# A change to a kernel

A Trainium2 kernel in raw Bass. Each change is traced through the code before it is run; then its result is given, and at the end why.

## The inputs

From the reference program:

~~~python
D_MODEL = 1024
BATCH = 1
SEQ = 128
DEPTH = 1
DEC_BATCH = 1
DEC_SEQ = 512
PAST_LEN = 128
GRID_W = 64
SSD_EXPAND = 2
SSD_D_INNER = SSD_EXPAND * D_MODEL
SSD_HEADDIM = 64
SSD_HEADS = SSD_D_INNER // SSD_HEADDIM
SSD_GROUPS = 8
D_STATE = 128
CONV_W = 5
CHUNK = 128
XBC_DIM = SSD_D_INNER + 2 * SSD_GROUPS * D_STATE
N_HEADS = 16
N_KV_HEADS = 4
HEAD_DIM = D_MODEL // N_HEADS
Q_BLOCK = 128
ROPE_THETA = 10000.0
N_KEYS = 128
N_EXPERTS = N_KEYS * N_KEYS
PEER_HEADS = 8
PEER_TOPK = 16
PEER_DQ = 256
TOK_BLOCK = 128
EPS = 1e-6
IN_SIZES = (SSD_D_INNER, XBC_DIM, SSD_HEADS, SSD_HEADS, N_HEADS * HEAD_DIM,
            N_KV_HEADS * HEAD_DIM, N_KV_HEADS * HEAD_DIM, D_MODEL, D_MODEL)
IN_DIM = SSD_D_INNER + XBC_DIM + 2 * SSD_HEADS + N_HEADS * HEAD_DIM + 2 * N_KV_HEADS * HEAD_DIM + 2 * D_MODEL
kernel_name = "hybrid_ssd_gqa_peer_diffusion_step"
~~~

The reference program's inputs, by name, type and shape:

~~~text
x_prompt: float32 [1, 128, 1024]
x_sample: float32 [1, 512, 1024]
cache_k: float32 [1, 1, 128, 4, 64]
cache_v: float32 [1, 1, 128, 4, 64]
state_ssm_fwd: float32 [1, 1, 32, 64, 128]
state_ssm_bwd: float32 [1, 1, 32, 64, 128]
c: float32 [1, 1024]
c_ctx: float32 [1024]
w_ada: float32 [1, 1024, 6144]
b_ada: float32 [1, 6144]
norm1_w: float32 [1, 1024]
norm2_w: float32 [1, 1024]
w_in: float32 [1, 1024, 9792]
conv_w: float32 [1, 5, 4096]
conv_b: float32 [1, 4096]
a_log_f: float32 [1, 32]
a_log_b: float32 [1, 32]
dt_bias_f: float32 [1, 32]
dt_bias_b: float32 [1, 32]
d_skip: float32 [1, 32]
ssd_norm_w: float32 [1, 2048]
w_ssd_out: float32 [1, 2048, 1024]
q_norm_w: float32 [1, 64]
k_norm_w: float32 [1, 64]
w_attn_out: float32 [1, 1024, 1024]
w_o: float32 [1, 1024, 1024]
w_pq: float32 [1, 1024, 2048]
peer_keys: float32 [1, 8, 2, 128, 128]
peer_u: float32 [1, 16384, 1024]
peer_v: float32 [1, 16384, 1024]
final_norm_w: float32 [1024]
~~~

## The kernel

This version passes the check below. Parts that the changes do not touch are left out, as marked.

~~~python
from contextlib import ExitStack
import concourse.bass as bass
from concourse import mybir
F32 = mybir.dt.float32
F32R = mybir.dt.float32r
U32 = mybir.dt.uint32
BF16 = mybir.dt.bfloat16
ALU = mybir.AluOpType
ACT = mybir.ActivationFunctionType
AX = mybir.AxisListType
P = 128
D = 1024
KD = D // P
T = 640
NT = T // P
# ... lines 16 to 18 left out
HEADS, HP, NS, GROUPS = 32, 64, 128, 8
# ... lines 20 to 23 left out
PH, TOPK, NKEYS = 8, 16, 128
SLOTS = PH * TOPK
NTS = 2
TS = NTS * P
TD = T - TS
NTD = NT - NTS
RING = 8
# ... lines 31 to 63 left out
        self.nc, self.K = nc, K
    def load(self, sp, n, slot):
        K = self.K
# ... lines 67 to 71 left out
        K = self.K
# ... lines 73 to 77 left out
        K = self.K
# ... lines 79 to 82 left out
        K = self.K
# ... lines 84 to 86 left out
        K = self.K
# ... lines 88 to 93 left out
def mm3(nc, out, lhs, rhs, first, last):
# ... lines 95 to 97 left out
    return nc.tensor.matmul(out, ll, rh, start=False, stop=last)
def phase_modulate(nc, K, ctx):
    S = Stream(nc, K)
    sem = K.phase_semaphores(ctx)
    sb = lambda n, s, d=F32: ctx.enter_context(nc.sbuf_tensor(n, s, d))
# ... lines 103 to 199 left out
    def _(dve):
# ... lines 201 to 216 left out
        for b in range(2):
            nc.vector.tensor_tensor(modc[:, 8 * b:8 * b + 8, :].rearrange("p (j h) c -> p j h c", h=2),
                                    ps_col[:, 2 * b:2 * b + 2, :].rearrange("p h (j x) -> p j h x", j=4)[:, :, :, 0:2],
                                    b_col[:, 8 * b:8 * b + 8].rearrange("p (j h) -> p j h", h=2).unsqueeze(3).to_broadcast([P, 4, 2, 2]),
# ... lines 221 to 234 left out
    K.x_turned, K.ada_taken, K.steps_split, K.steps_moved, K.lows_done = xT_done, ada_used, dtw_lo, dt_ev, hlo_done
    K.steps_mm, K.masks_made = dt_mm, iota_done
    @block.tensor
    def _(pe):
# ... lines 239 to 272 left out
        for kd in range(KD):
            pe.wait_ge(hlo_done, kd + 1)
            for lhs, rhs, first, last in ((dth, K.hT[0], kd == 0, False), (dth, K.hT[1], False, False), (dtl, K.hT[0], False, kd == KD - 1)):
                for h in range(2):
                    mm = nc.tensor.matmul(ps_dt[h][0:64, 0:TH], lhs[:, kd, :], rhs[:, kd, h * TH:(h + 1) * TH], start=first, stop=last)
# ... lines 278 to 284 left out
def phase_tokens(nc, K, ctx):
    S = Stream(nc, K)
    sem = K.phase_semaphores(ctx)
    sb = lambda n, s, d=F32: ctx.enter_context(nc.sbuf_tensor(n, s, d))
# ... lines 289 to 398 left out
    def _(pool):
# ... lines 400 to 403 left out
        for n, w in enumerate((wq, wk)):
            for f in range(2):
                part = w[:, :].rearrange("p (a f d) -> p a f d", a=2, f=2)[:, :, f, :].unsqueeze(1).to_broadcast([P, 4, 2, 16])
# ... lines 407 to 481 left out
    def _(dve):
        K.enter(dve)
        k = [0]
        def link(ins):
            k[0] += 1
            ins.then_inc(chain, 1)
            dve.wait_ge(chain, k[0])
        heads = lambda ap: ap.rearrange("p (h d) -> p h d", d=HD)
        def normed(i, t):
# ... lines 491 to 501 left out
            nc.vector.tensor_tensor(heads(x), heads(ps[t][:, 0:n * HD]), s.unsqueeze(2).to_broadcast([P, n, HD]),
# ... lines 503 to 507 left out
            if t == 0:
                full = w[:, :].unsqueeze(1).to_broadcast([P, n, HD])
# ... lines 510 to 521 left out
            tab = lambda f, j: rope[:, 0 if i < 2 else 1, f, j, t - 1].unsqueeze(1).to_broadcast([P, n, 2, 16])
            qo = (o[:, :] if i < 2 else kd[:, :, 0, :]).rearrange("p (h a f d) -> p h a f d" if i < 2 else "p h (a f d) -> p h a f d", a=2, f=2, d=16)
            for f, (j, op) in enumerate(((0, ALU.subtract), (1, ALU.add))):
                link(nc.vector.tensor_tensor(t1[:, 0:n], a, tab(0, j), ALU.mult))
                link(nc.vector.tensor_tensor(t2[:, 0:n], b, tab(1, 1 - j), ALU.mult))
                last = nc.vector.tensor_tensor(qo[:, :, :, f, :], t1[:, 0:n], t2[:, 0:n], op)
                if f == 0 or i == 2:
                    link(last)
                else:
                    last.then_inc(src_done, 1)
# ... lines 532 to 540 left out
        b3 = bias[:, :].unsqueeze(1).to_broadcast([P, NT, 64])
# ... lines 542 to 556 left out
        nc.vector.tensor_tensor(dtA[:, :, :], K.dt[:, :, :], nega[:, :].unsqueeze(1).to_broadcast([P, NT, 64]),
# ... lines 558 to 569 left out
        for i in range(PAIRS):
# ... lines 571 to 575 left out
            if i == 0:
                dve.wait_ge(small, 32)
                dve.wait_ge(tr_done, turn[COLS] + 1)
                for b in range(2):
                    nc.vector.tensor_tensor(modc[:, 8 * b:8 * b + 8, :].rearrange("p (j h) c -> p j h c", h=2),
                                            ps_t[turn[COLS] % 2][:, 2 * b:2 * b + 2, :].rearrange("p h (j x) -> p j h x", j=4)[:, :, :, 0:2],
                                            b_col[:, 24 + 8 * b:32 + 8 * b].rearrange("p (j h) -> p j h", h=2).unsqueeze(3).to_broadcast([P, 4, 2, 2]),
# ... lines 583 to 596 left out
    def _(pe):
        K.enter(pe)
        def rows(b):
# ... lines 600 to 662 left out
        def sums_by_head():
            pe.wait_ge(row_ev, 1)
            for c in range(NT):
                for d, tri in enumerate((K.tri_le, K.tri_ge)):
                    at, cols = 32 * d + 64 * (c // 4), slice(c % 4 * P, (c % 4 + 1) * P)
                    mm = nc.tensor.matmul(ps_row[at:at + 32, cols], dtA[:, c, 32 * d:32 * d + 32], tri[:, :], start=True, stop=True)
            mm.then_inc(sums_mm, 1)
        pe.wait_ge(row_zero, 1)
        rows(0)
# ... lines 672 to 676 left out
        rows(1)
# ... lines 678 to 681 left out
        rows(2)
        unit(4)
        unit(5)
        rows(3)
# ... lines 686 to 690 left out
def phase_attention(nc, K, ctx):
    S = Stream(nc, K)
    sem = K.phase_semaphores(ctx)
    sb = lambda n, s, d=F32: ctx.enter_context(nc.sbuf_tensor(n, s, d))
    SCALE = float(HD) ** -0.5
    STEPS = [(hp, qt) for hp in range(NH // 2) for qt in range(1, NT)]
# ... lines 697 to 699 left out
    J = len(STEPS)
# ... lines 701 to 710 left out
    nb = sb("a_nb", [P, J, 2, 2]); nmax = sb("a_nmax", [P, J, 2, 2]); sm = sb("a_sum", [P, J, 2, 2]); rc = sb("a_rc", [P, J, 2, 2])
# ... lines 712 to 746 left out
    def _(pe):
        def qk(j):
# ... lines 749 to 751 left out
            def score(e, at, n, q_tile, key):
                rows = slice(64 * e, 64 * e + 64)
                return nc.tensor.matmul(ps_s[:, e, at:at + n], K.QT[rows, hp, q_tile * P:(q_tile + 1) * P],
                                        K.KT[rows, hp // 2, key:key + n], start=True, stop=True)
# ... lines 756 to 774 left out
        def pv(i):
            hp, half = PARTS[i]
            kv = slice((hp // 2) * HD, (hp // 2 + 1) * HD)
            rows = [slice(64 * e, 64 * e + 64) for e in range(2)]
            pe.wait_ge(ptev, 2 * (4 * hp + 2 * half + 2))
            if half == 0:
                for e in range(2):
                    nc.tensor.matmul(ps_o[rows[e], 2 * P:3 * P], K.vals[:, 0, kv], PT0[:, e, :], start=True, stop=True)
            for kt in range(NT):
                for e in range(2):
                    mm = nc.tensor.matmul(ps_o[rows[e], 0:2 * P], K.vals[:, kt + 1, kv], PT[i % 2][:, e, kt, :],
# ... lines 786 to 820 left out
    def _(dve):
        K.enter(dve)
        dve.wait_ge(par_in, 32)
        def maxima(j):
            dve.wait_ge(sc_done, 2 * j + 2)
            ins = nc.vector.tensor_reduce(nmax[:, j, :, 0], scores, axis=AX.X, op=ALU.max, negate=True)
            if first(j):
                ins = nc.vector.tensor_reduce(nmax[:, j, :, 1], scores0, axis=AX.X, op=ALU.max, negate=True)
            ins.then_inc(mx_done, 1)
            dve.wait_ge(mx_done, j + 1)
            n = 2 if first(j) else 1
            nc.vector.tensor_scalar(nb[:, j, :, 0:n], nmax[:, j, :, 0:n], SCALE, None, ALU.mult).then_inc(nb_done, 1)
        def normalise(j, e):
# ... lines 834 to 837 left out
            ins = nc.vector.tensor_scalar(prob[j % 2][:, e, :], prob[j % 2][:, e, :], rc[:, j, e, 0:1], None, ALU.mult)
            if first(j):
                ins = nc.vector.tensor_scalar(prob0[:, e, :], prob0[:, e, :], rc[:, j, e, 1:2], None, ALU.mult)
            ins.then_inc(pn_done, 1)
        def output(i):
# ... lines 843 to 846 left out
            at = P + 2 * P * half
            nc.vector.tensor_copy(K.QT[:, hp, at:at + 2 * P], ps_o[:, 0:2 * P]).then_inc(oev, 1)
# ... lines 849 to 882 left out
        K.last_output = lambda dve: output(len(PARTS) - 1)
        K.last_convolution = last_convolution
        K.leave(dve)
    @block.scalar
    def _(act):
        K.enter(act)
        act.wait_ge(zero, 1)
        def exponentials(j, e):
# ... lines 891 to 893 left out
            ins = nc.scalar.activation(prob[j % 2][:, e, :], scores[:, e, :], ACT.Exp, bias=nb[:, j, e, 0:1], scale=SCALE,
                                       accum_out=sm[:, j, e, 0:1])
            if first(j):
                ins = nc.scalar.activation(prob0[:, e, :], scores0[:, e, :], ACT.Exp, bias=nb[:, j, e, 1:2], scale=SCALE,
                                           accum_out=sm[:, j, e, 1:2])
            ins.then_inc(exp_done, 1)
        def evacuate(j, e):
# ... lines 901 to 905 left out
            at = P * ((qt - 1) % 2)
            nc.scalar.activation(PT[i % 2][:, e, 0:4, at:at + P], ps_t[:, :, :], ACT.Copy)
            if first(j):
                nc.scalar.activation(PT0[:, e, :], first_turn, ACT.Copy)
            nc.scalar.activation(PT[i % 2][:, e, 4, at:at + P], last_turn, ACT.Copy).then_inc(ptev, 1)
# ... lines 911 to 935 left out
        K.last_silu = lambda act: silu(GROUPS - 1)
        K.leave(act)
    K.last_store, K.xc_out = (lambda sp: store_xc(sp, GROUPS - 1)), xc_out
    K.all_sums, K.outputs_copied = pv_done, oev
def phase_attn_out(nc, K, ctx):
    S = Stream(nc, K)
    sem = K.phase_semaphores(ctx)
    sb = lambda n, s, d=F32: ctx.enter_context(nc.sbuf_tensor(n, s, d))
# ... lines 944 to 1020 left out
    K.yb_evicted, K.yb_out = ev_done, out_done
def phase_ssd(nc, K, ctx):
    S = Stream(nc, K)
    sem = K.phase_semaphores(ctx)
    sb = lambda n, s, d=F32: ctx.enter_context(nc.sbuf_tensor(n, s, d))
    pb = lambda n, s: ctx.enter_context(nc.psum_tensor(n, s, F32))
    XW = HPG * HP
    STEPS = GROUPS * NT
# ... lines 1029 to 1058 left out
    def per_head(ap, n):
        return ap.unsqueeze(len(ap.shape)).to_broadcast(list(ap.shape) + [n])
    def decay(row, c, g):
        return K.decay[:, row, 4 * g + c * HEADS:4 * g + c * HEADS + HPG]
    PIECES = [(u, i) for u in range(N_ZG) for i in range(NT if u % 2 == 0 else 4)]
    def pieces_by(q):
        last = len(PIECES) - 4
        if q < 0:
            return 0
        return (q + 1) * last // STEPS if q < STEPS else last + min(4, q - STEPS)
# ... lines 1069 to 1085 left out
    def _(sp):
# ... lines 1087 to 1123 left out
        for q in range(SLOTQ + 1):
# ... lines 1125 to 1130 left out
            if q >= 1:
# ... lines 1132 to 1134 left out
                if f is not None:
# ... lines 1136 to 1146 left out
    def _(pool):
        K.enter(pool)
        pool.wait_ge(par_in, 16)
        def carry(g, n):
# ... lines 1151 to 1154 left out
            pool.wait_ge(st_done, NT * g + (ORDER.index(c) + 1))
# ... lines 1156 to 1170 left out
        def mask(b):
            rows = sums[b % 2][:, :, :, :]
            pool.wait_ge(sums_in[b % 2], 16 * (b // 2 + 1))
            nc.gpsimd.tensor_tensor(rows, rows, outside[:, :, :].unsqueeze(2).to_broadcast([P, 2, HPG, P]), ALU.add).then_inc(masked, 1)
# ... lines 1175 to 1178 left out
        for q in range(SLOTQ):
# ... lines 1180 to 1185 left out
            if b is not None:
# ... lines 1187 to 1192 left out
    def _(pe):
# ... lines 1194 to 1230 left out
        def piece(u, i):
# ... lines 1232 to 1243 left out
            else:
# ... lines 1245 to 1249 left out
                for k in range(4 * half, 4 * half + 4):
                    for lhs, rhs, first, last in ((wh, K.hT[0], k == 0, False), (wh, K.hT[1], False, False),
                                                  (wl, K.hT[0], False, k == KD - 1)):
                        for h in range(2):
                            mm = nc.tensor.matmul(ps_g[:, h, 0:TH], lhs[:, k, cols], rhs[:, k, h * TH:(h + 1) * TH],
                                                  start=first, stop=last)
                if half:
                    mm.then_inc(g_mm, 1)
        for q in range(SLOTQ):
# ... lines 1259 to 1268 left out
            if f is not None:
                outputs(f)
            if b is not None:
                scores(b)
            if a is not None:
# ... lines 1274 to 1278 left out
    def _(act):
# ... lines 1280 to 1297 left out
        def exps(b):
# ... lines 1299 to 1303 left out
            for d, out in enumerate((M[b % 2], B[b % 2])):
                for h in range(HPG):
                    at = c * HEADS + 4 * g + h
                    nc.scalar.activation(out[:, h, :], sums[b % 2][:, d, h, :], ACT.Exp,
                                         bias=K.offsets[:, d, at:at + 1]).then_inc(E_done, 1)
# ... lines 1309 to 1338 left out
        for q in range(SLOTQ + 1):
            a, b, f = ssd_steps(q)
            todo = pieces_of(q) if q < SLOTQ else []
            if b is not None:
# ... lines 1343 to 1345 left out
            if ssd_steps(q - 1)[2] is not None:
# ... lines 1347 to 1349 left out
            if a is not None:
# ... lines 1351 to 1357 left out
    def _(dve):
        K.enter(dve)
        def weighted(a):
# ... lines 1361 to 1364 left out
            for d, row in ((0, 1), (1, 4)):
                ins = nc.vector.tensor_tensor(heads(xs[a % 2][:, d, :]), heads(xb[g % 2][:, c, 0:XW]), per_head(decay(row, c, g), HP),
                                              ALU.mult)
            ins.then_inc(xs_done, 1)
        def mix(b):
# ... lines 1370 to 1374 left out
            nc.vector.tensor_tensor(m, m, ps_sc.unsqueeze(1).to_broadcast([P, HPG, P]), ALU.mult).then_inc(M_done, 1)
        def finish(f):
# ... lines 1377 to 1382 left out
            if c:
                at = 4 * g + c * HEADS
                nc.vector.tensor_tensor(t3[:, :, :].rearrange("p a (h d) -> p a h d", h=HPG),
                                        ps_so[:, :, :].rearrange("p a (h d) -> p a h d", h=HPG),
                                        per_head(K.decay[:, 0:4:3, at:at + HPG], HP), ALU.mult).then_inc(t3_done, 1)
# ... lines 1388 to 1398 left out
        for q in range(SLOTQ + 1):
# ... lines 1400 to 1402 left out
            if f is not None:
                finish(f)
            if a is not None:
                weighted(a)
            if b is not None:
# ... lines 1408 to 1411 left out
def phase_ssd_out(nc, K, ctx):
    S = Stream(nc, K)
    sem = K.phase_semaphores(ctx)
    sb = lambda n, s, d=F32: ctx.enter_context(nc.sbuf_tensor(n, s, d))
# ... lines 1416 to 1419 left out
    K.merged_hi_last = sb("o_mhl", [P, 2, T], F32R)
# ... lines 1421 to 1426 left out
    K.merged_hi = sb("o_mh", [P, 6, T], F32R)
    ps = [[ctx.enter_context(nc.psum_tensor(f"o_ps{s}{i}", [P, 512], F32)) for i in range(4)] for s in range(2)]
    diag = mb[1][:, 0, :].rearrange("p (t c) -> p t c", t=NT)
    HALF = (slice(0, 3), slice(3, NT))
# ... lines 1431 to 1446 left out
    def _(sp):
        K.enter(sp)
        def rows(g):
# ... lines 1450 to 1456 left out
        rows(0)
        sp.dma_start(wc[:, :], K.ssd_norm_w).then_inc(w_in, 16)
        rows(1)
        rows(2)
        S.load(sp, U_SO + 3, 1)
        for g in range(3, GROUPS):
            rows(g)
# ... lines 1464 to 1475 left out
    def _(pe):
# ... lines 1477 to 1487 left out
        def transposes(k):
# ... lines 1489 to 1494 left out
            for b in range(2):
                for t in range(HALF[b].start, HALF[b].stop):
                    at = (t - HALF[b].start) * P
                    mm = nc.tensor.transpose(tr_bank(k, b)[:, at:at + P], y[g % 3][:, t, (k % 2) * P:(k % 2 + 1) * P], K.ident[:, :])
# ... lines 1499 to 1535 left out
    def _(pool):
        K.enter(pool)
        pool.wait_ge(row_done, 2)
        for c in range(4):
            pool.wait_ge(sig_done, 2 * c + 2)
            nc.gpsimd.tensor_tensor(ga[c % 2][:, :, :], ga[c % 2][:, :, :], rrow[:, :].unsqueeze(1).to_broadcast([P, 2, T]),
# ... lines 1542 to 1626 left out
    K.all_products, K.merged_split = mm_done, ml
def phase_mix_out(nc, K, ctx):
    S = Stream(nc, K)
    sem = K.phase_semaphores(ctx)
    sb = lambda n, s, d=F32: ctx.enter_context(nc.sbuf_tensor(n, s, d))
# ... lines 1632 to 1640 left out
    hf = lambda t: hfS[t] if t < NTS else K.h32[:, :, (t - NTS) * P:(t - NTS + 1) * P]
# ... lines 1642 to 1715 left out
        K.last_transposes = lambda pe: transposes(NT - 1)
# ... lines 1717 to 1805 left out
        split(0)
        normed(3)
        residual(1, 4)
        split(1)
        normed(4)
        split(2)
        split(3)
        split(4)
        K.leave(dve)
    K.rows_scaled, K.rows_split, K.rows_out = scaled, hl, x_out
def phase_route(nc, K, ctx):
    S = Stream(nc, K)
    sem = K.phase_semaphores(ctx)
    sb = lambda n, s, d=F32: ctx.enter_context(nc.sbuf_tensor(n, s, d))
    LOW = -3.0e38
# ... lines 1821 to 1835 stand in the diff
    BLOCKS = [(0, 1, 3, 8), (24, 4, 4, 4), (40, 8, 8, 1), (48, 0, 1, 16)]
    ps_S = ctx.enter_context(nc.psum_tensor("r_psS", [P, 2, TS], F32))
    ps_D = [ctx.enter_context(nc.psum_tensor(f"r_psD{m}", [P, TD], F32)) for m in range(2)]
    ps = [ps_S[:, 0, :], ps_D[0][:, :], ps_S[:, 1, :], ps_D[1][:, :]]
    ps_k = [ctx.enter_context(nc.psum_tensor(f"r_pk{i}", [P, 2, 2, NKEYS], F32)) for i in range(3)]
    ps_u = [ctx.enter_context(nc.psum_tensor(f"r_pu{m}", [P, TD], F32)) for m in range(2)]
    ps_t = ps_u[1][:, :].rearrange("p (r c) -> p r c", r=3)
    HALVES = 2 * len(EARLY)
    HELD = (1, 2, 2, 2, 2, 2, 2, 2)
    behind_queries = lambda h: range(sum(HELD[:h]), sum(HELD[:h]) + min(h, 1))
    behind_scores = lambda h: range(sum(HELD[:h]) + min(h, 1), sum(HELD[:h + 1]))
    LATE = range(sum(HELD), HALVES)
    low = K.merged_lo[:, :, :].rearrange("p k t -> p (k t)")
    uh, ul = ([low[:, (2 * r + m) * KD * P:(2 * r + m + 1) * KD * P].rearrange("p (k c) -> p k c", k=KD) for m in range(2)] for r in range(2))
    uh_done = sem("r_uh_done"); um_done = sem("r_um_done"); ul_in = [sem("r_ul_in0"), sem("r_ul_in1")]
    ur = [sb(f"r_ur{m}", [P, KD, P]) for m in range(2)]
    ua = [sb(f"r_ua{m}", [P, TD]) for m in range(2)]
    u_in = [sem("r_u_in0"), sem("r_u_in1")]; u_mm = sem("r_u_mm"); u_ev = sem("r_u_ev"); a_out = [sem("r_a_out0"), sem("r_a_out1")]
    k_in = sem("r_k_in"); mm_done = sem("r_mm"); q_done = sem("r_q_done"); sc_mm = sem("r_sc_mm"); sc_done = sem("r_sc_done")
    x_eq = sem("r_x_eq"); x_mul = sem("r_x_mul"); x_sum = sem("r_x_sum"); x_done = sem("r_x_done")
# ... lines 1856 to 1861 stand in the diff
    @block.sync
    def _(sp):
        K.enter(sp)
        sp.dma_start(keys[:, :, :], K.keys_t).then_inc(k_in, 16)
        for i in range(2):
            load_early(sp, i)
        S.load(sp, U_PQ + 3, (U_PQ + 3) % 2)
        for n in range(U_PQ + 4, U_PQ + 3 + PH):
            sp.wait_ge(K.w_hi_done, n - 1)
            sp.dma_start(K.raw[n % 2][:, :], K.w_stream[n]).then_inc(K.w_loaded[n % 2], 16)
        K.leave(sp)
    @block.gpsimd
    def _(pool):
        K.enter(pool)
        def early_lo(i):
            m = i % 2
            pool.wait_ge(um_done, i + 1)
            nc.gpsimd.dma_start(ul[m].rearrange("p k c -> p (k c)"), K.u_early[i // 2, m], accum_op=ALU.add).then_inc(ul_in[m], 16)
        for i in range(2):
            early_lo(i)
        def lows(h):
            for i in behind_queries(h):
                if i + 2 < HALVES:
                    early_lo(i + 2)
            S.add_raw(pool, h + (U_PQ + 2), h % 2)
# ... lines 1887 to 1895 stand in the diff
            nc.gpsimd.tensor_tensor(found, found, fr[:, :, :, :, :].rearrange("p c t e k -> p (c t) (e k)"), ALU.mult).then_inc(x_mul, 1)
            pool.wait_ge(x_mul, h + 1)
            for i, n in enumerate((8 * TOPK, 4 * TOPK, 2 * TOPK)):
                nc.gpsimd.tensor_tensor(found[:, :, 0:n], found[:, :, 0:n], found[:, :, n:2 * n], ALU.add).then_inc(x_sum, 1)
                pool.wait_ge(x_sum, 3 * h + i + 1)
            pair = found.rearrange("p (c t) n -> p c t n", c=2)
# ... lines 1902 to 1907 stand in the diff
        K.clear_previous(pool)
        K.leave(pool)
    @block.tensor
    def _(pe):
        K.enter(pe)
        def queries(h, s):
            if h < 2:
                S.ready(pe, h + U_PQ)
            else:
                S.ready_added(pe, h + U_PQ)
            if not (isinstance(h, int) and h == 0):
                pe.wait_ge(q_done, 4 * h)
            wh, wl = (w[s][:, :].rearrange("p (k c) -> p k c", k=KD) for w in (K.whi, K.wlo))
            def product(m, sides):
                cols = slice(m * P, (m + 1) * P)
                for k in range(KD):
                    for lhs, r, first, last in ((wh, 0, k == 0, False), (wh, 1, False, False), (wl, 0, False, k == KD - 1)):
                        for side in sides:
                            mm = nc.tensor.matmul(ps[2 * m + side], lhs[:, k, cols], (K.h2S, K.h2D)[side][r][:, k, :], start=first, stop=last)
# ... lines 1927 to 1955 left out
        for h in range(PH):
# ... lines 1957 to 1966 left out
        pe.wait_ge(x_done, LOOKED_UP)
        pe.wait_ge(slot_done, PH)
# ... lines 1969 to 1977 left out
    def _(act):
        K.enter(act)
        def copies(h, s):
            act.wait_ge(mm_done, h + 1)
            act.sem_inc(K.hilo_free, 1)
            if not (isinstance(h, int) and h < 2):
                act.wait_ge(sc_mm, h - 1)
            for m in range(2):
                for a in range(2):
                    nc.scalar.activation(q[s][:, m, PART[a]], ps[2 * m + a], ACT.Copy).then_inc(q_done, 1)
        def score_copies(h, s):
            act.wait_ge(sc_mm, h + 1)
            if not (isinstance(h, int) and h < 2):
                act.wait_ge(top_done, h - 1)
            for b in range(3):
                n = 2 if b < 2 else 1
# ... lines 1994 to 2001 stand in the diff
            act.wait_ge(sub_done, h + 1)
            nc.scalar.activation(be[:, :, :], bs[:, :, :], ACT.Exp).then_inc(be_done, 1)
        def early_hi(i):
            m = i % 2
            act.wait_ge(u_in[m], 16 * (i // 2 + 1))
            if i >= 2:
                act.wait_ge(u_mm, i - 1)
            nc.scalar.activation(uh[m], ur[m][:, :, :], ACT.Copy).then_inc(uh_done, 1)
            act.wait_ge(uh_done, i + 1)
            nc.scalar.activation(ul[m], uh[m].bitcast(F32), ACT.Copy, scale=-1.0).then_inc(um_done, 1)
        def early_gelu(i):
            m = i % 2
            act.wait_ge(u_mm, i + 1)
            if i + 2 < HALVES:
# ... lines 2016 to 2022 left out
        early_hi(0)
        early_hi(1)
        for h in range(PH):
            copies(h, h % 2)
            for i in behind_queries(h):
                early_gelu(i)
                if i + 2 < HALVES:
                    early_hi(i + 2)
            score_copies(h, h % 2)
            S.hi(act, h + (U_PQ + 2), h % 2)
            S.minus_hi(act, h + (U_PQ + 2), h % 2)
            for i in behind_scores(h):
                early_gelu(i)
                if i + 2 < HALVES:
# ... lines 2037 to 2043 stand in the diff
        gate_exp(PH - 1)
        for m in range(2):
            act.wait_ge(a_out[m], 16 * len(EARLY))
        for t in range(NTD):
            act.wait_ge(tr_done, t + 1)
            nc.scalar.activation(K.slotsT[:, :, t * P:(t + 1) * P], ps_t[:, :, :], ACT.Copy).then_inc(ev_done, 1)
        K.leave(act)
    @block.vector
    def _(dve):
        K.enter(dve)
        done = [0]
        def stage(instructions):
            for ins in instructions:
# ... lines 2057 to 2082 stand in the diff
                   nc.vector.tensor_scalar(ki[:, 1], ki[:, 2], 2, None, ALU.logical_shift_right)])
            stage([nc.vector.tensor_copy(kf[:, :, :], ki[:, :, :, :].rearrange("p c t k -> p c (t k)"))])
            stage([nc.vector.tensor_scalar(ka[:, 0], kf[:, 0], 3.0, None, ALU.min),
                   nc.vector.tensor_scalar(ka[:, 1], kf[:, 1], 10.0, 6.0, ALU.min, ALU.max),
                   nc.vector.tensor_scalar(ka[:, 2], kf[:, 2], 48.0, 40.0, ALU.min, ALU.max)])
            stage([nc.vector.tensor_tensor(kp[:, 0], ka[:, 1], ka[:, 2], ALU.add),
                   nc.vector.scalar_tensor_tensor(kp[:, 1], ka[:, 1], 4.0, ka[:, 2], ALU.mult, ALU.add)])
            kcf = kc[:, :, :, :].rearrange("p c t k -> p c (t k)")
            stage([nc.vector.tensor_tensor(kcf[:, 0], kp[:, 0], ka[:, 0], ALU.add),
                   nc.vector.scalar_tensor_tensor(kp[:, 1], ka[:, 0], 8.0, kp[:, 1], ALU.mult, ALU.add)])
# ... lines 2093 to 2100 stand in the diff
        def look_up(h):
# ... lines 2102 to 2107 stand in the diff
                stage([nc.vector.tensor_tensor(found[:, :, 0:n], found[:, :, 0:n], found[:, :, n:2 * n], ALU.add)])
            pair = found.rearrange("p (c t) n -> p c t n", c=2)
            stage([nc.vector.tensor_tensor(slots[:, 0:2, :, slot], pair[:, :, :, 0:TOPK], pair[:, :, :, TOPK:2 * TOPK], ALU.add)])
        def weights(h):
            slot = slice(TOPK * h, TOPK * (h + 1))
            dve.wait_ge(be_done, h + 1)
            stage([nc.vector.tensor_reduce(sm[:, :], be[:, :, :], axis=AX.X, op=ALU.add)])
            stage([nc.vector.reciprocal(sm[:, :], sm[:, :])])
            nc.vector.tensor_tensor(slots[:, 2, :, slot], be[:, :, :], sm[:, :].unsqueeze(2).to_broadcast([P, NT, TOPK]),
                                    ALU.mult).then_inc(slot_done, 1)
            dve.wait_ge(slot_done, h + 1)
        S.lo(dve, U_PQ + 1, 1)
        dve.wait_ge(K.rows_out, 16 * NT)
        stage([nc.vector.tensor_copy(name[:, 0, 0:1], K.iota[:, 61:62]),
# ... lines 2122 to 2129 stand in the diff
        nc.vector.tensor_copy(K.sgate[:, :, :], slots[:, 2, 0:NTS, :]).then_inc(chain, 1)
        K.leave(dve)
G_PAIRED = 5
def phase_gates(nc, K, ctx):
    sem = K.phase_semaphores(ctx)
    sb = lambda n, s, d=F32: ctx.enter_context(nc.sbuf_tensor(n, s, d))
    TB, Q, HOT = 64, 8, 3
    STEPS, BLOCKS = TB // Q, TD // TB
    ALL = TD // Q
    hots = [sb("e_hot", [P, Q, P])] + [v.rearrange("p (q c) -> p q c", q=Q) for v in
            [K.ysum[:, i, :] for i in range(2)] + [K.h32[:, :, :].rearrange("p k t -> p (k t)")[:, i * D:(i + 1) * D] for i in range(3)]]
    oj, oi = hots[0:HOT], hots[HOT:2 * HOT]
    identr = sb("e_identr", [P, P], F32R)
    stage = [sb(f"e_st{i}", [P, P, TB]) for i in range(2)]
    ps_h = [ctx.enter_context(nc.psum_tensor(f"e_ph{i}", [P, 4, P], F32)) for i in range(2)]
    ps = [[ctx.enter_context(nc.psum_tensor(f"e_ps{u}{i}", [P, Q // 2, P], F32)) for i in range(2)] for u in range(2)]
    ps_iota = ctx.enter_context(nc.psum_tensor("e_iota", [P, P], F32))
# ... lines 2147 to 2149 left out
    K.ae_in = sem("p_ae_in"); K.ve_in = [sem("p_ve_in0"), sem("p_ve_in1")]
    K.gate_products, K.gates_copied, K.rows_copied, K.last_gates = mm_done, ev_done, row_done, stage[(BLOCKS - 1) % 2]
    block = K.block
    @block.sync
    def _(sp):
# ... lines 2155 to 2161 left out
        for b in range(G_PAIRED):
            sp.wait_ge(ev_done, 2 * STEPS * (b + 1))
            rows = K.g_pairs[:, :, b].rearrange("n j i t -> j n (i t)")
            sp.dma_start(rows, stage[b % 2][:, :, :].rearrange("p (n i) t -> p n (i t)", i=2)).then_inc(out[b % 2], 16)
        K.leave(sp)
    @block.vector
    def _(dve):
# ... lines 2169 to 2171 left out
        iota = ps_iota[:, :].unsqueeze(1).to_broadcast([P, Q, P])
        for g in range(ALL):
# ... lines 2174 to 2176 left out
            key = lambda r: K.slotsT[:, r, Q * g:Q * (g + 1)].unsqueeze(2).to_broadcast([P, Q, P])
# ... lines 2178 to 2181 left out
    def _(pool):
        K.enter(pool)
        for g in range(ALL):
            pool.wait_ge(hot_done, 2 * g + 1)
            nc.gpsimd.tensor_tensor(oi[g % HOT][:, :, :], oi[g % HOT][:, :, :],
                                    K.slotsT[:, 2, Q * g:Q * (g + 1)].unsqueeze(2).to_broadcast([P, Q, P]), ALU.mult).then_inc(weighted, 1)
# ... lines 2188 to 2190 left out
    def _(pe):
        K.enter(pe)
        def rows(t):
# ... lines 2194 to 2201 left out
        for g in range(ALL):
            if g < NTS:
                rows(g)
# ... lines 2205 to 2215 left out
    def _(act):
        K.enter(act)
        nc.scalar.activation(identr[:, :], K.ident[:, :], ACT.Copy).then_inc(id_done, 1)
        for g in range(ALL):
# ... lines 2220 to 2226 left out
            for h in range(2):
                act.wait_ge(mm_done, 2 * g + h + 1)
                at = Q * i + Q // 2 * h
                nc.scalar.activation(stage[b % 2][:, :, at:at + Q // 2].rearrange("p i t -> p t i"),
                                     ps[g % 2][h][:, :, :], ACT.Copy).then_inc(ev_done, 1)
        K.leave(act)
def phase_experts(nc, K, ctx):
    sem = K.phase_semaphores(ctx)
    sb = lambda n, s, d=F32: ctx.enter_context(nc.sbuf_tensor(n, s, d))
    TB = 64
    CYCLE, LEAD = 6, 4
    PART = (0, 3, 6, 8, 10, 12)
    R = N_PLAIN
    early_of = lambda r: ((r - LEAD) // CYCLE, (r - LEAD) % CYCLE) if LEAD <= r < R - LEAD else None
    COUNT = [4 if early_of(r) is None else (5, 5, 5, 4, 5, 4)[early_of(r)[1]] for r in range(R)]
    FIRST = [sum(COUNT[:r]) for r in range(R)]
# ... lines 2243 to 2246 left out
    G = [sb(f"p_g{i}", [P, TD // TB, 2, TB]) for i in range(2)]
# ... lines 2248 to 2363 left out
    def _(pe):
# ... lines 2365 to 2378 left out
        def output(r):
# ... lines 2380 to 2382 left out
            first, last = r == 0, r == R - 1
# ... lines 2384 to 2386 left out
            for o, (t, d) in enumerate(OUTS):
                tc, dc = slice(t * P, (t + 1) * P), slice(d * 512, (d + 1) * 512)
                for c in range(2):
                    nc.tensor.matmul(ps_y[o][:, :], Wh[s][:, c, tc], vh[:, c, dc], start=first and c == 0, stop=False)
                    nc.tensor.matmul(ps_y[o][:, :], Wh[s][:, c, tc], vl[:, c, dc], start=False, stop=False)
                    mm = nc.tensor.matmul(ps_y[o][:, :], Wl[s][:, c, tc], vh[:, c, dc], start=False, stop=last and c == 1)
                if last and o in (1, 3):
# ... lines 2394 to 2414 left out
    def _(act):
# ... lines 2416 to 2431 left out
        def slot_gelu(r, part):
            at = 8 * (r % 2)
            a, b = (0, COUNT[r] - 2) if part == 0 else (COUNT[r] - 2, COUNT[r])
            act.wait_ge(dot_done, FIRST[r] + b)
            nc.scalar.activation(sg[:, at + a:at + b], sa[:, at + a:at + b], ACT.Gelu_apprx_tanh).then_inc(sg_done, 1)
# ... lines 2437 to 2463 left out
    def _(dve):
# ... lines 2465 to 2473 left out
        def gated(n, a):
            dve.wait_ge(g_in[n % 2], 32 * (n // 2 + 1))
            for c in range(2):
                rows = a[:, c, :].rearrange("p (b t) -> p b t", t=TB)
                ins = nc.vector.tensor_tensor(rows, rows, G[n % 2][:, :, c, :], ALU.mult)
            ins.then_inc(w_done, 1)
# ... lines 2480 to 2490 left out
        def dot(r, j):
            k = FIRST[r] + j
            b, t, at = k % RING, k // SLOTS, 8 * (r % 2) + j
            dve.wait_ge(K.gathered[b], 16 * (k // RING + 1))
            nc.vector.tensor_tensor_reduce(uv[:, b, 0:D], uv[:, b, 0:D], K.hrow[:, t, :], 1.0, 0.0, ALU.mult, ALU.add,
                                           sa[:, at:at + 1]).then_inc(dot_done, 1)
        def slot_weight(r, part):
            a, b = (0, COUNT[r] - 2) if part == 0 else (COUNT[r] - 2, COUNT[r])
            at, k = 8 * (r % 2), FIRST[r] + a
            dve.wait_ge(sg_done, 2 * r + part + 1)
            nc.vector.tensor_tensor(sw[:, at + a:at + b], sg[:, at + a:at + b],
                                    K.sgate[:, k // SLOTS, k % SLOTS:k % SLOTS + b - a], ALU.mult).then_inc(sw_done, 1)
            dve.wait_ge(sw_done, 2 * r + part + 1)
        def take(r, j):
            k = FIRST[r] + j
            b, t, at = k % RING, k // SLOTS, 8 * (r % 2) + j
            if k:
                dve.wait_ge(v_done, k)
            nc.vector.scalar_tensor_tensor(ys[:, t, :], uv[:, b, D:2 * D], sw[:, at:at + 1], ys[:, t, :], ALU.mult, ALU.add).then_inc(v_done, 1)
# ... lines 2510 to 2582 left out
def run_phase(nc, K, phase, begins=True, ends=True):
    if begins:
        K.new_ctx, K.new_sems, K.phases_left = ExitStack(), [], K.phases_run
        K.phases_run += 1
    phases_left, sem_ctx, sems = K.phases_left, K.new_ctx, K.new_sems
    def phase_semaphores(ctx):
        def sem(name):
            sems.append(sem_ctx.enter_context(nc.semaphore(name)))
            return sems[-1]
        return sem
    def clear_previous(pool):
        if begins:
            for s in K.previous_sems:
                pool.sem_clear(s)
    def enter(engine):
        if begins and phases_left:
            engine.wait_ge(K.left, 5 * phases_left)
    def leave(engine):
        if ends:
# ... lines 2602 to 2608 stand in the diff
def build(nc, K):
    ctx = ExitStack()
    with ctx:
        sb = lambda n, s, d=F32: ctx.enter_context(nc.sbuf_tensor(n, s, d))
        sem = lambda n: ctx.enter_context(nc.semaphore(n))
        K.raw = [sb(f"w_raw{i}", [P, 8 * UC]) for i in range(2)]
        K.whi = [sb(f"w_hi{i}", [P, 8 * UC], F32R) for i in range(2)]
        K.wlo = [sb(f"w_lo{i}", [P, 8 * UC], F32R) for i in range(2)]
        K.w_loaded = [sem("w_loaded0"), sem("w_loaded1")]
        K.previous_ctx, K.previous_sems = ExitStack(), []
        K.left, K.phases_run = sem("phases_left"), 0
        K.block = ctx.enter_context(nc.Block())
        K.w_hi_done, K.w_lo_done, K.hilo_free = (sem(n) for n in ("w_hi_done", "w_lo_done", "hilo_free"))
        K.w_minus_done, K.w_added = sem("w_minus_done"), [sem("w_added0"), sem("w_added1")]
        K.ident, K.ones, K.iota = sb("ident", [P, P]), sb("ones", [P, P]), sb("iota", [P, P])
        K.tri_le, K.tri_gt, K.tri_ge, K.tri_lt = (sb(n, [P, P]) for n in ("tri_le", "tri_gt", "tri_ge", "tri_lt"))
        K.mul1, K.add1, K.mul2, K.add2 = (sb(n, [P, KD, 2]) for n in ("mul1", "add1", "mul2", "add2"))
        K.silu_c = sb("silu_c", [P, KD, 2])
        K.ssq = sb("ssd_ssq", [P, NT, GROUPS])
        K.dt, K.offsets = sb("dt", [P, NT, 64]), sb("offsets", [P, 2, NT * HEADS])
        K.decay = sb("decay", [P, 6, NT * HEADS])
# ... lines 2630 to 2645 left out
        K.so_free = sem("so_free")
        with ExitStack() as m:
            K.merged = m.enter_context(nc.sbuf_tensor("merged", [P, KD, T], F32))
        K.merged_lo = sb("merged_lo", [P, KD, T], F32R)
# ... lines 2650 to 2652 left out
        K.h2D = [sb(f"h2D{i}", [P, KD, TD], F32R) for i in range(2)]
        flat = K.merged[:, :, :].rearrange("p k t -> p (k t)")
        K.hrow, K.ysum = (flat[:, i * NTS * D:(i + 1) * NTS * D].rearrange("p (t d) -> p t d", t=NTS) for i in range(2))
        K.sidx, K.sgate = (flat[:, 4 * D + i * NTS * SLOTS:4 * D + (i + 1) * NTS * SLOTS].bitcast(d).rearrange("p (t s) -> p t s", t=NTS)
                           for i, d in enumerate((U32, F32)))
        K.g_out = [sem("g_out0"), sem("g_out1")]
        K.gathered = [sem(f"gathered{b}") for b in range(RING)]
        with ExitStack() as s:
            v_at = nc.sbuf_base
            K.h2S = [s.enter_context(nc.sbuf_tensor(f"h2S{i}", [P, KD, TS], F32R)) for i in range(2)]
            K.h32 = s.enter_context(nc.sbuf_tensor("h32", [P, KD, TD], F32))
# ... lines 2664 to 2666 left out
            K.hidden_early = nc.alloc_sbuf_tensor_at("p_ae", [P, 2, TD], F32, offset=nc.sbuf_base + 9 * 4 * P + 16 * 4 * D)
            run_phase(nc, K, phase_route, begins=False)
            run_phase(nc, K, phase_gates, ends=False)
        run_phase(nc, K, phase_experts, begins=False)
# ... lines 2671 to 2674 left out
def kernel(**inputs):
# ... lines 2676 to 2683 left out
    at = pack_units(a["w_attn_out"][0])
# ... lines 2685 to 2694 left out
    stream = np.concatenate([tok, ssd, at, zg, so, pack_units(a["w_o"][0]), pack_units(a["w_pq"][0]), exp])
# ... lines 2696 to 2721 left out
    K = Shared()
# ... lines 2723 to 2730 left out
        setattr(K, name, nc.dram_tensor(name, shape, F32, kind="Internal").ap())
# ... lines 2732 to 2737 left out
~~~

## The check

Each version is built for the chip and then run in the instruction-level simulator with its race detector on. The run must end, and the outputs must be finite and agree with the reference within bounds. A version can fail by a data race, a semaphore race, a deadlock, NaN or inf, wrong values, a read of memory that it has not written, or a refusal by the build. The simulator fills memory that was never written with NaN and refuses most reads of bytes that still belong to an earlier tile.

## Change 1, to the kernel above

~~~diff
--- before.py
+++ after.py
@@ -1821,15 +1821,18 @@
     keys = sb("r_keys", [P, 2 * PH, NKEYS])
     q = [sb(f"r_q{i}", [P, 2, T]) for i in range(2)]
     sc = [sb(f"r_sc{i}", [P, NT, 2, NKEYS]) for i in range(2)]
-    v16 = sb("r_v16", [P, NT, 2, TOPK]); i16 = sb("r_i16", [P, NT, 2, TOPK], U32); f16 = sb("r_f16", [P, NT, 2, TOPK], BF16)
+    v16s = [sb(f"r_v16{i}", [P, NT, 2, TOPK]) for i in range(2)]; i16 = sb("r_i16", [P, NT, 2, TOPK], U32); f16 = sb("r_f16", [P, NT, 2, TOPK], BF16)
     NC = 64
-    cand = sb("r_cand", [P, NT, NC])
+    cands = [sb(f"r_cand{i}", [P, NT, NC]) for i in range(2)]; cand_done = sem("r_cand_done")
     bv = sb("r_bv", [P, NT, TOPK])
     ki = sb("r_ki", [P, 3, NT, TOPK], U32); kf = sb("r_kf", [P, 3, NT * TOPK])
     ka = sb("r_ka", [P, 3, NT * TOPK]); kp = sb("r_kp", [P, 2, NT * TOPK]); kc = sb("r_kc", [P, 2, NT, TOPK], BF16)
     name = sb("r_name", [P, 2, TOPK]); names = sb("r_names", [P, 2, TOPK, TOPK], BF16)
-    eq = sb("r_eq", [P, 2, NT, TOPK, TOPK], BF16)
-    fr = sb("r_fr", [P, 2, NT, TOPK, TOPK], BF16); f_done = sem("r_f_done"); fr_done = sem("r_fr_done"); bs = sb("r_bs", [P, NT, TOPK]); be = sb("r_be", [P, NT, TOPK])
+    spare = K.h32[:, :, :].rearrange("p k t -> p (k t)")
+    pairs = 2 * NT * TOPK * TOPK // 2
+    in_spare = lambda i: spare[:, i * pairs:(i + 1) * pairs].bitcast(BF16).rearrange("p (c t e k) -> p c t e k", c=2, t=NT, e=TOPK)
+    eqs = [sb("r_eq", [P, 2, NT, TOPK, TOPK], BF16)[:, :, :, :, :], in_spare(0)]
+    frs = [sb("r_fr", [P, 2, NT, TOPK, TOPK], BF16)[:, :, :, :, :], in_spare(1)]; f_done = sem("r_f_done"); fr_done = sem("r_fr_done"); bs = sb("r_bs", [P, NT, TOPK]); be = sb("r_be", [P, NT, TOPK])
     sm = sb("r_sm", [P, NT])
     slots = sb("r_slots", [P, 3, NT, SLOTS])
     PART = (slice(0, TS), slice(TS, T))
@@ -1856,6 +1859,13 @@
     LOOKED_UP = PH - 1; named = sem("r_named")
     chain = sem("r_chain"); top_done = sem("r_top"); sub_done = sem("r_sub"); be_done = sem("r_be_done"); slot_done = sem("r_slot")
     tr_done = sem("r_tr"); ev_done = sem("r_ev")
+    def candidates(engine, h):
+        v16, cand = v16s[h % 2], cands[h % 2]
+        for at, a0, na, nb in BLOCKS:
+            ins = engine.tensor_tensor(cand[:, :, at:at + na * nb].rearrange("p t (a b) -> p t a b", a=na),
+                                       v16[:, :, 0, a0:a0 + na].unsqueeze(3).to_broadcast([P, NT, na, nb]),
+                                       v16[:, :, 1, 0:nb].unsqueeze(2).to_broadcast([P, NT, na, nb]), ALU.add)
+        ins.then_inc(cand_done, 1)
     def load_early(queue, i):
         queue.dma_start(ur[i % 2][:, :, :].rearrange("p k c -> p (k c)"), K.u_early[i // 2, i % 2]).then_inc(u_in[i % 2], 16)
     block = K.block
@@ -1887,9 +1897,13 @@
             for i in behind_scores(h):
                 if i + 2 < HALVES:
                     early_lo(i + 2)
-        lows(0)
-        for h in range(LOOKED_UP):
-            lows(h + 1)
+        def pairs_added(h):
+            pool.wait_ge(top_done, h + 1)
+            if h >= 2:
+                pool.wait_ge(sub_done, h - 1)
+            candidates(nc.gpsimd, h)
+        def look_up(h):
+            eq, fr = eqs[h % 2], frs[h % 2]
             pool.wait_ge(x_eq, 2 * h + 2)
             pool.wait_ge(fr_done, 2 * h + 2)
             found = eq[:, :, :, :, :].rearrange("p c t e k -> p (c t) (e k)")
@@ -1902,6 +1916,13 @@
             nc.gpsimd.tensor_tensor(slots[:, 0:2, :, TOPK * h:TOPK * (h + 1)], pair[:, :, :, 0:TOPK], pair[:, :, :, TOPK:2 * TOPK],
                                     ALU.add).then_inc(x_done, 1)
             pool.wait_ge(x_done, h + 1)
+        lows(0)
+        for h in range(LOOKED_UP):
+            lows(h + 1)
+            pairs_added(h)
+            if h:
+                look_up(h - 1)
+        look_up(LOOKED_UP - 1)
         for s in range(2):
             pool.wait_ge(K.w_added[s], 16 * PH // 2)
         pool.sem_inc(K.w_lo_done, PH)
@@ -1994,8 +2015,9 @@
                 nc.scalar.activation(sc[s][:, 2 * b:2 * b + n, :, :], ps_k[b][:, 0:n, :, :], ACT.Copy).then_inc(sc_done, 1)
         def replicas(h):
             act.wait_ge(f_done, h + 1)
-            if h:
-                act.wait_ge(x_mul, h)
+            if h >= 2:
+                act.wait_ge(x_mul, h - 1)
+            fr = frs[h % 2]
             for c in range(2):
                 nc.scalar.activation(fr[:, c, :, :, :], f16[:, :, c, :].unsqueeze(3).to_broadcast([P, NT, TOPK, TOPK]), ACT.Copy).then_inc(fr_done, 1)
         def gate_exp(h):
@@ -2037,7 +2059,9 @@
                     early_hi(i + 2)
             if h:
                 replicas(h - 1)
-                gate_exp(h - 1)
+            if h >= 2:
+                gate_exp(h - 2)
+        gate_exp(PH - 2)
         for i in LATE:
             early_gelu(i)
         replicas(PH - 1)
@@ -2057,26 +2081,30 @@
                 done[0] += 1
                 ins.then_inc(chain, 1)
             dve.wait_ge(chain, done[0])
-        def top16(rows):
+        def top16(rows, found=None):
             stage(nc.vector.max(best[:, 0:8], values) for values, best, _ in rows)
             stage(nc.vector.max_index(index[:, 0:8], best[:, 0:8], values) for values, best, index in rows)
             stage(nc.vector.match_replace(out=values, in_to_replace=best[:, 0:8], in_values=values, imm_value=LOW)
                   for values, best, _ in rows)
             stage(nc.vector.max(best[:, 8:16], values) for values, best, _ in rows)
-            stage(nc.vector.max_index(index[:, 8:16], best[:, 8:16], values) for values, best, index in rows)
+            last = [nc.vector.max_index(index[:, 8:16], best[:, 8:16], values) for values, best, index in rows]
+            if found is None:
+                stage(last)
+            else:
+                last[-1].then_inc(found, 1)
         def search(h, s):
             dve.wait_ge(sc_done, 3 * h + 3)
-            top16([(sc[s][:, t, c, :], v16[:, t, c, :], i16[:, t, c, :]) for t in range(NT) for c in range(2)])
-            for at, a0, na, nb in BLOCKS:
-                ins = nc.vector.tensor_tensor(cand[:, :, at:at + na * nb].rearrange("p t (a b) -> p t a b", a=na),
-                                              v16[:, :, 0, a0:a0 + na].unsqueeze(3).to_broadcast([P, NT, na, nb]),
-                                              v16[:, :, 1, 0:nb].unsqueeze(2).to_broadcast([P, NT, na, nb]), ALU.add)
-            ins.then_inc(top_done, 1)
+            v16 = v16s[s]
+            top16([(sc[s][:, t, c, :], v16[:, t, c, :], i16[:, t, c, :]) for t in range(NT) for c in range(2)], top_done)
+            dve.wait_ge(top_done, h + 1)
+            if h:
+                dve.wait_ge(fr_done, 2 * h)
+            nc.vector.tensor_copy(f16[:, :, :, :], i16[:, :, :, :]).then_inc(f_done, 1)
+        def choose(h):
+            cand, eq = cands[h % 2], eqs[h % 2]
             if h:
                 weights(h - 1)
-                dve.wait_ge(fr_done, 2 * h)
-            nc.vector.tensor_copy(f16[:, :, :, :], i16[:, :, :, :]).then_inc(f_done, 1)
-            dve.wait_ge(top_done, h + 1)
+            dve.wait_ge(cand_done, h + 1)
             top16([(cand[:, t], bv[:, t, :], ki[:, 2, t, :]) for t in range(NT)])
             nc.vector.tensor_tensor(bs[:, :, :], bv[:, :, :], bv[:, :, 0:1].to_broadcast([P, NT, TOPK]), ALU.subtract).then_inc(sub_done, 1)
             stage([nc.vector.tensor_scalar(ki[:, 0], ki[:, 2], 3, None, ALU.logical_shift_right),
@@ -2093,8 +2121,8 @@
             stage([nc.vector.tensor_tensor(kcf[:, 1], kp[:, 1], kf[:, 2], ALU.subtract)])
             if h == 0:
                 dve.wait_ge(named, 1)
-            if h:
-                dve.wait_ge(x_done, h)
+            if h >= 2:
+                dve.wait_ge(x_done, h - 1)
             for c in range(2):
                 nc.vector.tensor_tensor(eq[:, c, :, :, :], kc[:, c, :, :].unsqueeze(2).to_broadcast([P, NT, TOPK, TOPK]),
                                         names[:, c, :, :].unsqueeze(1).to_broadcast([P, NT, TOPK, TOPK]), ALU.is_equal).then_inc(x_eq, 1)
@@ -2102,6 +2130,7 @@
             slot = slice(TOPK * h, TOPK * (h + 1))
             dve.wait_ge(x_eq, 2 * h + 2)
             dve.wait_ge(fr_done, 2 * h + 2)
+            eq, fr = eqs[h % 2], frs[h % 2]
             found = eq[:, :, :, :, :].rearrange("p c t e k -> p (c t) (e k)")
             stage([nc.vector.tensor_tensor(found, found, fr[:, :, :, :, :].rearrange("p c t e k -> p (c t) (e k)"), ALU.mult)])
             for n in (8 * TOPK, 4 * TOPK, 2 * TOPK):
@@ -2122,8 +2151,14 @@
                nc.vector.tensor_copy(name[:, 0, 1:TOPK], K.iota[:, 46:61]),
                nc.vector.tensor_scalar(name[:, 1, :], K.iota[:, 0:TOPK], -1.0, 64.0, ALU.mult, ALU.add)])
         nc.vector.tensor_copy(names[:, :, :, :], name[:, :, :].unsqueeze(3).to_broadcast([P, 2, TOPK, TOPK])).then_inc(named, 1)
-        for h in range(PH):
+        for h in range(PH - 1):
             search(h, h % 2)
+            if h:
+                choose(h - 1)
+        choose(PH - 2)
+        search(PH - 1, (PH - 1) % 2)
+        candidates(nc.vector, PH - 1)
+        choose(PH - 1)
         look_up(PH - 1)
         weights(PH - 1)
         nc.vector.scalar_tensor_tensor(K.sidx[:, :, :], slots[:, 0, 0:NTS, :], float(NKEYS), slots[:, 1, 0:NTS, :], ALU.mult, ALU.add).then_inc(chain, 1)
@@ -2602,7 +2637,7 @@
             engine.drain().then_inc(K.left, 1)
     K.phase_semaphores, K.clear_previous, K.enter, K.leave = phase_semaphores, clear_previous, enter, leave
     with ExitStack() as ctx:
-        phase(nc, K, ctx); print("SB", phase, nc.sbuf_base)
+        phase(nc, K, ctx)
     if ends:
         K.previous_ctx.close()
         K.previous_ctx, K.previous_sems = K.new_ctx, K.new_sems
~~~

### Trace

1. Hunks in order.
- 1821: `v16s`, `cands` doubled; new semaphore `cand_done`; `eqs[1]`, `frs[1]` become bf16 views of `K.h32`.
- 1856: `candidates(engine, h)` writes `cands[h%2]` from `v16s[h%2]`, increments `cand_done`.
- 1887, 1902: Pool loop becomes `lows(h+1)`, `pairs_added(h)`, `look_up(h-1)`.
- 1994: `replicas` waits `x_mul >= h-1`, writes `frs[h%2]`.
- 2037: `gate_exp` lags two heads; `gate_exp(6)` follows the loop.
- 2057: `search` split into `search` and `choose`; `top_done` moves to the last `max_index`.
- 2093: the write of `eq` waits `x_done >= h-1`.
- 2102: DVE `look_up` picks `eqs[1]`, `frs[1]`.
- 2122: new DVE order; head 7's candidates on DVE.
- 2602: a print removed.

2. Views of `K.h32`. It holds KD*TD = 8*384 = 3072 fp32 per partition. `pairs` = 2*5*256/2 = 1280; the views take 0:1280 and 1280:2560, inside 3072, and 2560 bf16 matches (2,5,16,16). New SBUF: 640 B (`v16`) plus 1280 B (`cand`); the total cannot be formed. Does anything still use `h32`? Its printed earlier use is `hf(t)` in phase_mix_out; route has `begins=False`, so `enter` waits for nothing. First writes: `frs[1]` in `replicas(1)`, `eqs[1]` in `choose(1)`, both behind `sc_done`, `sc_mm`, `q_done`, `mm_done`, whose matmuls read `K.h2D`. The lines reading `hf` are left out. Later, phase_gates begins with `K.left` waits on drains, which orders its reuse.

3. Program orders.
- DVE: S0, S1, C0, S2, C1, ..., S6, C5, C6, S7, cand7, C7, look_up(7), weights(7).
- ACT, trip h: copies(h), score_copies(h), `S.hi`, `minus_hi`, replicas(h-1), gate_exp(h-2); then gate_exp(6), replicas(7), gate_exp(7).
- Pool: lows0, lows1, pairs0, lows2, pairs1, look0, ..., lows7, pairs6, look5, look6.

4. Deadlock among these?
- S(h) needs `sc_done >= 3h+3` (ACT trip h) and `fr_done >= 2h`, replicas(h-1), also trip h. That needs `f_done >= h` (S(h-1)) and `x_mul >= h-2`, Pool look(h-3), needing C(h-3), which precedes S(h-1).
- gate_exp(h-2) in trip h needs `sub_done >= h-1`, C(h-2), after S(h-1): needs trip h-1 only up to replicas(h-2). C(h-2) needs weights(h-3), `be_done >= h-2`, gate_exp(h-3) in trip h-1; and `cand_done >= h-1`, pairs(h-2), behind lows(h-1). lows(h-1) waits on `um_done` and on the stream's ACT work; with matching arguments `h + U_PQ + 2` that is trip h-1, though `add_raw` is left out.
- Reverse: trip h needs `mm_done >= h+1`; queries(h) calls `ready_added(h + U_PQ)`, lows(h-2), behind pairs(h-4) and look(h-5): S(h-4), C(h-5), replicas(h-5). All earlier. With the PE running a head ahead (left out), trip h could need lows(h-1), behind pairs(h-3), look(h-4): still earlier than trip h. `early_gelu` in trip h needs `u_mm`, hence `early_lo` from lows(h) at the latest, behind pairs(h-2) (S(h-2), `sub_done >= h-3`: C(h-4)) and look(h-3) (C(h-3), replicas(h-3)). C(h-3) follows S(h-2), which needs replicas(h-3) of trip h-2, and gate_exp(h-4), trip h-2. No cycle.
- Tail: C6 needs gate_exp(5), trip 7, after replicas(6), needing S6 and `x_mul >= 5` (look4, C4). S7 follows C6 and needs `fr_done >= 14`, replicas(6). gate_exp(6) needs C6; C7 needs gate_exp(6); replicas(7) needs S7 and `x_mul >= 6` (look5). look6 needs C6. Every wait is reachable.

5. `v16s`. S(h) overwrites `v16s[h%2]`, read by Pool's candidates(h-2). C(h-2) waits `cand_done >= h-1` and stands before S(h): C0 before S2, C4 before S6, C5 before S7. Only the last of the four Pool instructions increments; the Trainium skill, "GPSIMD Engine Reference", states each Q7 core serves its own partitions and starts the next instruction as soon as it finishes its share, and all four instructions map partitions alike. Pool's read follows `top_done >= h+1`; the `max` writes were staged earlier.

6. `cands`. BLOCKS cover 0:24, 24:40, 40:48, 48:64, disjoint and complete. Pool writes `cands[h%2]` after `sub_done >= h-1`, from the subtract of C(h-2). In C, `top16` with `found=None` stages the last `max_index` reading `cand`, so the subtract issues after a wait on it. For h=7 DVE writes `cands[1]`, last read in C5 and staged. Operands are fp32 SBUF with three free dims and step-0 broadcasts; Pool has no PSUM operand here.

7. `cand_done` from two engines. Pool gives 1 to 7; DVE gives the eighth. C6 waits `>= 7` before cand7 is issued, so DVE's increment follows all of Pool's, and `>= 8` can be met only by it. Unambiguous.

8. `top_done` on the last `max_index` of ten. The other nine carry no increment, and the copy to `f16` reads all of `i16` after `dve.wait_ge(top_done, h + 1)`. The skill, "PSUM — Partial Sum Buffer", states the VectorE queue is strict FIFO; the wait is on the last writer, a true semaphore wait. score_copies waits `top_done >= h-1`, the end of S(h-2)'s reads of `sc[s]`: closed.

9. `i16`, single buffer. S(h) ends with the copy reading `i16`, incrementing only `f_done`. S(h+1) writes `i16` in its second stage, after waiting on the `chain` increments of its first-stage `max` instructions, issued after the copy on the same FIFO queue. That wait covers it; the tightest case is S0 to S1. `f16`: the copy waits `fr_done >= 2h`, replicas(h-1) finished reading. replicas(h) waits `f_done >= h+1`; the value h+2 needs `fr_done >= 2h+2`, so no overtaking.

10. `bs`, `be`. C(h) calls weights(h-1) first, waiting `be_done >= h`, so gate_exp(h-1) has read `bs` before the subtract rewrites it. gate_exp(h) writes `be` after `sub_done >= h+1`, issued after weights(h-1) waited `slot_done >= h`. weights runs for 0 to 6 in C1 to C7, then 7: `slot_done` reaches 8. gate_exp order on ACT is 0..5, 6, 7, matching `be_done`.

11. `bv`, `kc`. Does C(h+1) overwrite `bv` while the subtract reads it? Staged shifts follow the subtract, and their wait precedes C(h+1). `kc` is read by the `is_equal` pair; staged instructions of C(h+1) are waited on before `kcf` is written. C6 to S7 and cand7 to C7 share no further buffer; cand7 reads `v16s[1]` after `top_done >= 8`.

12. `eqs`, `frs`. C(h) writes `eqs[h%2]` after `x_done >= h-1`, look(h-2) complete: h=2 waits 1, h=7 waits 6 (look5, `eqs[1]`). replicas(h) waits `x_mul >= h-1`, the only read of `frs[h%2]` by look(h-2). Pool look(h) waits `x_eq`, `fr_done >= 2h+2`, each from one engine in order. Does `frs[h%2]` match head h? replicas(h) copies `f16` from S(h), held until `fr_done`; yes. `x_sum` counts 3h+i+1 hold, as look runs 0..6 in order. Pool adds write `slots` rows 0:2 for heads 0 to 6, DVE row 2 per head and rows 0:2 for head 7: disjoint.

13. Final reads of `slots`. The `K.sidx` instruction reads `slots[:, 0:2, 0:NTS, :]` for all heads, including columns 96:112 written by Pool's look6 (`x_done` = 7). Before the change, head 7 waited `x_done >= 7` ahead of its `eq` write. Now C7 waits `x_done >= 6` only. DVE look_up(7) waits `x_eq >= 16`, `fr_done >= 16`; replicas(7) waited `x_mul >= 6`, look5. weights(7) waits `be_done >= 8`, from `sub_done`. Between `weights(PH - 1)` and the `sidx` line no wait stands. An indirect path through PE? `pe.wait_ge(x_done, LOOKED_UP)` orders the PE only, and DVE waits on nothing PE does after it. Nothing orders Pool's write of head 6 before DVE's read.

14. Weighing. No deadlock, build refusal or ambiguous wait follows from the printed lines; `h32` reuse stays open on unprinted lines. The missing edge in step 13 is absent on every schedule, even though look6 probably finishes in time and values may be right. The forecast is a data race on `slots` between Pool's look_up(6) and the `K.sidx` read.

Verdict before the run: it fails with a data race (chance of passing: 7 in 100).

### Result

The version failed with a data race.

~~~text
RaceCondition: Single-core race (core 0)
READ(r_slots) without proper synchronization with prior op WRITE(r_slots) which is Pool instruction #292, but this READ is only synchronized with Pool instructions through #287.
Prior Instruction I-14057 :  PL TensorTensor wait:S[r_x_sum]>=21 out=[dt.float32@r_slots_set+96:[[1920, 128], [128, 10], [1, 16]]] in=[dt.bfloat16@r_eq_set:[[2560, 128], [256, 10], [1, 16]], dt.bfloat16@r_eq_set+16:[[2560, 128], [256, 10], [1, 16]]] op=AluOpType.add  update:S[r_x_done]++1
Current Instruction I-16708 : DVE TensorScalarPtr wait:S[r_slot]>=8 out=[dt.uint32@merged_set+4096:[[5120, 128], [1, 256]]] in=[dt.float32@r_slots_set:[[1920, 128], [1, 256]], 128, dt.float32@r_slots_set+640:[[1920, 128], [1, 256]]] op0=AluOpType.mult reverse0=False op1=AluOpType.add reverse1=False apply_transpose=False is_tensor_scalar_addr=False is_scalar_tensor_tensor=True is_tensor_tensor_scan=False negate_second_output=False  update:S[r_chain]++1
~~~

## Trying a fix

Step 13 found this fault. Pool #292, waiting `r_x_sum` >= 21, is look6's add into `slots` from column 96; the DVE read into `merged_set` is the `K.sidx` line, ordered only through Pool #287. The repair must supply a DVE wait for `x_done` >= `LOOKED_UP` before that line.

~~~diff
--- before.py
+++ after.py
@@ -2162,4 +2162,5 @@
         look_up(PH - 1)
         weights(PH - 1)
+        dve.wait_ge(x_done, LOOKED_UP)
         nc.vector.scalar_tensor_tensor(K.sidx[:, :, :], slots[:, 0, 0:NTS, :], float(NKEYS), slots[:, 1, 0:NTS, :], ALU.mult, ALU.add).then_inc(chain, 1)
         nc.vector.tensor_copy(K.sgate[:, :, :], slots[:, 2, 0:NTS, :]).then_inc(chain, 1)
~~~

Pool raises `x_done` to 7 exactly once per lookup, so the wait for 7 is met only after the add for head 6, and that add needs nothing DVE does after `weights(PH - 1)`; no deadlock arises. The `K.sgate` read follows and reads DVE-written rows. The remaining risk is a fault hidden so far: reuse of `K.h32` on unprinted lines, or phase_gates, whose entry waits on drains. Most of the route phase had already been traced in order when the race was raised. Chance of passing: 85 in 100.

The patched version passed the check.

The run confirms the missing edge: with the wait for `x_done` >= `LOOKED_UP`, the check passes, though the patched version was not run on a chip. This cures the fault. Pool adds one to `x_done` at each of its seven lookups, so the count reaches 7 only at the add for head 6; it is not raised to 7 once per lookup. The wait stands after `weights(PH - 1)`, so head 7's lookup and weights on DVE may still overlap Pool's `look_up(6)`, and no part of the change is given up. No other printed place needs the same wait.

## Why change 1 failed

The rule comes from the Trainium skill, "Trainium Architecture — The Big Picture": engines run in parallel and synchronize only through semaphores, and unsynchronized access to the same memory is a real hazard. Before the change, `dve.wait_ge(x_done, h)` at head 7 also protected the last read. A chip is exposed too: if Pool lags, `K.sidx` takes stale bytes for head 6; whether Pool ever lags that far is not run.

The trace in hindsight. Step 13 decided it and holds: DVE's highest wait on `x_done` fell from 7 to 6.

Step 2 (readers of `hf` in `K.h32`) and step 4 (`add_raw`, the PE loop) rested on left-out lines. The patched version keeps the views, the engine orders and the `top_done` move, so the simulator found neither a race on `K.h32` nor a deadlock there. Steps 5, 8 and 9 leaned on FIFO queue order; the pass settles them for the simulator only. Step 14's "look6 probably finishes in time" is not run. The trace named no second fault, and the run showed none.

To carry over. When double-buffering relaxes a wait from `>= h` to `>= h - 1`, list everything else the old wait ordered, above all at the last trip. Check that the final reader of the other engine's results is still ordered after the last of them, by a wait for the semaphore's full count or through other waits.
